# A change to a kernel

A Trainium2 kernel in Tile. Each change is traced through the code before it is run; then its result is given, and at the end why.

## The inputs

From the reference program:

~~~python
D_MODEL = 1024
BATCH = 1
SEQ = 1024
DEPTH = 2
N_A_LAYERS = DEPTH // 2
N_B_LAYERS = DEPTH - N_A_LAYERS
GLA_HEADS = 4
GLA_DK = D_MODEL // 2
GLA_DV = D_MODEL
GLA_HK = GLA_DK // GLA_HEADS
GLA_HV = GLA_DV // GLA_HEADS
GLA_GATE_RANK = 16
GLA_GATE_NORM = 16.0
GLA_CHUNK = 64
DIFF_HEADS = 8
DIFF_HD = D_MODEL // (2 * DIFF_HEADS)
DIFF_VD = 2 * DIFF_HD
DIFF_QK = DIFF_HEADS * 2 * DIFF_HD
DIFF_V = DIFF_HEADS * DIFF_VD
Q_BLOCK = 128
ROPE_THETA = 10000.0
D_FF = 2816
CONV_WIDTH = 3
EPS = 1e-6
kernel_name = 'yoco_gla_diffattn_convffn'
_drawn_inputs = setup_inputs
def setup_inputs(seed: int = 0) -> dict:
    key = jax.random.key(seed)
    ks = jax.random.split(key, 24)
    def nrm(k, shape, scale):
        return jax.random.normal(k, shape, jnp.float32) * scale
    def gain(k, shape):
        return 1.0 + 0.02 * jax.random.normal(k, shape, jnp.float32)
    D = D_MODEL
    return {
        'x': nrm(ks[0], (BATCH, SEQ, D), 1.0),
        'attn_norm_w': gain(ks[1], (DEPTH, D)),
        'ffn_norm_w': gain(ks[2], (DEPTH, D)),
        'gla_w_qkvg': nrm(ks[3], (N_A_LAYERS, D, 2 * GLA_DK + 2 * GLA_DV), D ** -0.5),
        'gla_w_gk1': nrm(ks[4], (N_A_LAYERS, D, GLA_GATE_RANK), D ** -0.5),
        'gla_w_gk2': nrm(ks[5], (N_A_LAYERS, GLA_GATE_RANK, GLA_DK), GLA_GATE_RANK ** -0.5),
        'gla_b_gk': nrm(ks[6], (N_A_LAYERS, GLA_DK), 0.1),
        'gla_onorm_w': gain(ks[7], (N_A_LAYERS, GLA_HV)),
        'gla_w_o': nrm(ks[8], (N_A_LAYERS, GLA_DV, D), GLA_DV ** -0.5),
        'kv_norm_w': gain(ks[9], (D,)),
        'w_kv': nrm(ks[10], (D, DIFF_QK + DIFF_V), D ** -0.5),
        'diff_w_q': nrm(ks[11], (N_B_LAYERS, D, DIFF_QK), D ** -0.5),
        'diff_lambda': nrm(ks[12], (N_B_LAYERS, 4, DIFF_HD), 0.1),
        'diff_subln_w': gain(ks[13], (N_B_LAYERS, DIFF_VD)),
        'diff_w_o': nrm(ks[14], (N_B_LAYERS, DIFF_V, D), DIFF_V ** -0.5),
        'ffn_w_in': nrm(ks[15], (DEPTH, D, 2 * D_FF), D ** -0.5),
        'ffn_conv_w': nrm(ks[16], (DEPTH, CONV_WIDTH, 2 * D_FF), CONV_WIDTH ** -0.5),
        'ffn_conv_b': nrm(ks[17], (DEPTH, 2 * D_FF), 0.02),
        'ffn_w_out': nrm(ks[18], (DEPTH, D_FF, D), D_FF ** -0.5),
        'final_norm_w': gain(ks[19], (D,)),
    }
def setup_inputs(seed=0):
    import zlib
    import numpy as np
    out = dict(_drawn_inputs(seed))
    spreads = {}
    factors = {'ffn_norm_w': 2.716,
     'gla_onorm_w': 3.798,
     'kv_norm_w': 3.954,
     'diff_subln_w': 5.78,
     'final_norm_w': 2.83}
    for name, (base, spread) in spreads.items():
        noise = np.random.default_rng([zlib.crc32(name.encode()), seed]).standard_normal(out[name].shape)
        drawn = base * np.exp(spread * noise) if base else spread * noise
        out[name] = __import__('jax').numpy.asarray(drawn.astype(out[name].dtype))
    for name, factor in factors.items():
        out[name] = (out[name] * factor).astype(out[name].dtype)
    return out
~~~

## The kernel

This version passes the check below. Parts that the changes do not touch are left out, as marked.

~~~python
import math
from collections import deque
from contextlib import ExitStack
import concourse.bass as bass
import concourse.tile as tile
from concourse import mybir
from concourse._compat import with_exitstack
F32 = mybir.dt.float32
F32R = mybir.dt.float32r
BF16 = mybir.dt.bfloat16
AF = mybir.ActivationFunctionType
ALU = mybir.AluOpType
AX = mybir.AxisListType
P = 128
S = 1024
D = 1024
ND = D // P
NB = S // P
HALF = 512
EPS = 1e-6
GH, GK, GV, GR = 4, 128, 256, 16
AH, HD, VD = 8, 64, 128
DFF = 2816
NF = DFF // P
NSLOT = 43
LAM_INIT = 0.8 - 0.6 * math.exp(-0.3 * 1)
NEG = -3.0e38
G_ATTN0, G_FFN0, G_FFN1, G_KV, G_ATTN1, G_FINAL = range(6)
@with_exitstack
def trunk(
    ctx: ExitStack,
    tc: tile.TileContext,
    xT: bass.AP,
    gains: bass.AP,
    gk1: bass.AP,
    gk2: bass.AP,
    bgk: bass.AP,
    onorm: bass.AP,
    w_gla: bass.AP,
    w_go: bass.AP,
# ... lines 41 to 43 left out
    w_v: bass.AP,
    w_k: bass.AP,
    w_q: bass.AP,
    lam_p: bass.AP,
    subln: bass.AP,
    w_do: bass.AP,
    cos_t: bass.AP,
    sin_t: bass.AP,
# ... lines 52 to 54 left out
):
    nc = tc.nc
    PE, ACT, DVE, POOL = nc.tensor, nc.scalar, nc.vector, nc.gpsimd
    const = ctx.enter_context(tc.tile_pool(name="const", bufs=1))
    up = ctx.enter_context(tc.tile_pool(name="up", bufs=NSLOT))
    sm = ctx.enter_context(tc.tile_pool(name="sm", bufs=3))
    pp = ctx.enter_context(tc.tile_pool(name="pp", bufs=8, space=bass.MemoryType.PSUM))
    dram = ctx.enter_context(tc.tile_pool(name="dram", bufs=1, space=bass.MemoryType.DRAM))
    count = [0]
    def uid(s):
        count[0] += 1
        return f"{s}_{count[0]}"
    def U(name, dt=F32):
        return up.tile([P, 1026], dt, tag="u", name=uid(name))[:, 0:1024]
    def rawtile(name):
        return up.tile([P, 1024], F32, tag="raw", name=uid(name), bufs=4)
    def PS(name):
        return pp.tile([P, 512], F32, tag="p", name=uid(name))
    def H(hf):
        return slice(hf * HALF, (hf + 1) * HALF)
    def tt(eng, o, a, b, op):
        eng.tensor_tensor(out=o, in0=a, in1=b, op=op)
    def stt(eng, o, a, s, b, op0, op1):
        eng.scalar_tensor_tensor(out=o, in0=a, scalar=s, in1=b, op0=op0, op1=op1)
    def lo_of(eng, lo, x, hi, scale=1.0):
        stt(eng, lo, x, scale, hi.bitcast(F32), ALU.mult, ALU.subtract)
    ctx.enter_context(tc.manual_schedule(engines={PE.engine, ACT.engine, nc.sync.engine}))
    ACT.preload_act_table_set("natural_log_exp_and_others")
    gains_sb = const.tile([P, 6, ND], F32, name="gains_sb")
    nc.sync.dma_start(gains_sb, gains.rearrange("p (g d) -> p g d", g=6))
    ones = const.tile([P, P], F32, name="ones")
    POOL.memset(ones, 1.0)
    nhalf = const.tile([P, NB], F32, name="nhalf")
    POOL.memset(nhalf, -0.5)
    def gain(g, d):
        return gains_sb[:, g, d:d + 1]
    plan = []
    for c in range(1):
        plan.append((gk1, None))
    for hd in range(GH):
        for j in range(6):
            plan.append((w_gla[hd * 6 + j], None))
    for d in range(ND):
        plan.append((w_go[d], None))
    def plan_ffn(l):
        for i in range(NF):
            plan.append((w_in[l, i], None))
            plan.append((w_in[l, NF + i], None))
            if i % 2 == 0 and 2 <= i <= NF - 4:
                plan.append((w_out[l, i - 2], None))
                plan.append((w_out[l, i - 1], None))
        for f in range(NF - 4, NF):
            plan.append((w_out[l, f], None))
    plan_ffn(0)
    for c in range(2):
        for j in range(4):
            plan.append((w_v[c * 4 + j], (G_KV, 2 * j, 2)))
    for h in range(AH):
        plan.append((w_k[h], (G_KV, 0, 8)))
        plan.append((w_q[h], (G_ATTN1, 0, 8)))
    for h in range(AH):
        plan.append((w_do[h], None))
    plan_ffn(1)
    loaded, ready = deque(), deque()
    nxt = [0]
    LOADS = 3
    AHEAD = 2
    def emit_load():
        src, g = plan[nxt[0]]
        nxt[0] += 1
        raw = rawtile("raw")
        nc.sync.dma_start(raw, src)
        loaded.append((raw, g))
    def emit_split(eng=DVE):
        if not loaded:
            emit_load()
        raw, g = loaded.popleft()
        hi = U("wh", F32R)
        lo = U("wl", F32R)
        if g is not None:
            gi, k0, nk = g
            rv = raw.rearrange("p (k n) -> p k n", k=nk)
            gb = gains_sb[:, gi, k0:k0 + nk].unsqueeze(2).broadcast_to([P, nk, 1024 // nk])
            tt(DVE, rv, rv, gb, ALU.mult)
        ACT.activation(hi, raw, AF.Copy)
        if eng is POOL:
            tt(POOL, lo, raw, hi.bitcast(F32), ALU.subtract)
        else:
            lo_of(DVE, lo, raw, hi)
        ready.append((hi, lo))
    def prefetch(n, eng=DVE):
        while len(ready) < n and (loaded or nxt[0] < len(plan)):
            emit_split(eng)
        while nxt[0] < len(plan) and len(loaded) + len(ready) < max(n, LOADS):
            emit_load()
    def take():
        prefetch(1)
        r = ready.popleft()
        prefetch(AHEAD)
        return r
    def proj_half(w, X, hf, ps=None, ks=range(ND)):
        wh, wl = (t.rearrange("p (k n) -> p k n", k=ND) for t in w)
        o = PS("pf") if ps is None else ps
        for k in ks:
            xh, xl = X[k]
            PE.matmul(o, wh[:, k], xh[:, H(hf)], start=(k == 0), stop=False)
            PE.matmul(o, wl[:, k], xh[:, H(hf)], start=False, stop=False)
            PE.matmul(o, wh[:, k], xl[:, H(hf)], start=False, stop=(k == ND - 1))
        return o
    def proj_F(w, X):
        return [proj_half(w, X, hf) for hf in range(2)]
    def rsqrt_small(y, ssq_ps, n, width, eps=None):
        m = sm.tile([P, NB], F32, tag="rs_m", name=uid("rs_m"))[:, 0:width]
        t = sm.tile([P, NB], F32, tag="rs_t", name=uid("rs_t"))[:, 0:width]
        y0 = sm.tile([P, NB], F32, tag="rs_y", name=uid("rs_y"))[:, 0:width]
# ... lines 170 to 176 left out
        DVE.tensor_scalar(out=t, in0=t, scalar1=-0.5, scalar2=1.5, op0=ALU.mult, op1=ALU.add)
        tt(DVE, y, y0, t, ALU.mult)
    def bcast_rows(col8, hf):
        ps = PS("rb")
        for b in range(4):
            c = col8[:, 4 * hf + b:4 * hf + b + 1]
            PE.matmul(ps[:, b * P:(b + 1) * P], c.broadcast_to([P, P]), ident, start=True, stop=True)
        return ps
    def split(x, scale=1.0, eng=DVE):
        xh = U("xh", F32R)
        xl = U("xl", F32R)
        ACT.activation(xh, x, AF.Copy, scale=scale)
        if eng is POOL:
            tt(POOL, xl, x, xh.bitcast(F32), ALU.subtract)
        else:
            lo_of(DVE, xl, x, xh, scale)
        return xh, xl
    class Norm:
        def __init__(self, g=None, want_split=True):
            self.X, self.n, self.g, self.want = [], 0, g, want_split
        def add(self, x):
            d = self.n
            self.n += 1
            if self.want:
                self.X.append(split(x, scale=1.0 if self.g is None else gain(self.g, d)))
            if d == 0:
                self.acc = U("ssq")
                ACT.activation(self.acc, x, AF.Square)
            else:
                sq = U("sq")
                ACT.activation(sq, x, AF.Square)
                tt(POOL if d < ND - 1 else DVE, self.acc, self.acc, sq, ALU.add)
        def finish1(self):
            st = PS("st")
            for b in range(NB):
                PE.matmul(st[:, b:b + 1], self.acc[:, b * P:(b + 1) * P], ones[:, 0:1], start=True, stop=True)
            self.rtok = sm.tile([P, NB], F32, tag="rtok", name=uid("rtok"), bufs=2)
            rsqrt_small(self.rtok, st[:, 0:NB], D, NB)
        def finish2(self):
            self.rbc = U("rbc")
            for hf in range(2):
                DVE.tensor_copy(self.rbc[:, H(hf)], bcast_rows(self.rtok, hf))
    nm = Norm(G_ATTN0)
    for d in range(ND):
        t = U("x")
        nc.sync.dma_start(t, xT[d])
        if d == 0:
            prefetch(1)
        nm.add(t)
    X = nm.X
    tps = proj_F(take(), X)
    ident = const.tile([P, P], F32, name="ident")
    nc.sync.dma_start(ident, ident_t)
    g2raw = U("g2raw")[:, 0:512]
    nc.sync.dma_start(g2raw, gk2)
    g2h = const.tile([P, 512], F32R, name="g2h")
    ACT.activation(g2h, g2raw, AF.Copy)
    lo_of(DVE, g2h[64:96], g2raw[64:96], g2h[64:96])
    bgk_sb = const.tile([P, GH], F32, name="bgk_sb")
    nc.sync.dma_start(bgk_sb, bgk)
    on_bc = const.tile([P, GV], F32, name="on_bc")
    nc.sync.dma_start(on_bc, onorm)
    qscale = GK ** -0.5
    inv = 1.0 / 16.0
    def blocks(t):
        return t.rearrange("p (b t) -> p b t", t=P)
    class Decay:
        def __init__(self, hd):
            self.hd = hd
        def gate(self):
            bias = bgk_sb[:, self.hd:self.hd + 1]
            ab = U("ab")
            self.mn = U("mn")
            for hf in range(2):
                gp = PS("gp")
                PE.matmul(gp, g2h[:, self.hd * P:(self.hd + 1) * P], T[:, H(hf)], start=True, stop=True)
                ACT.activation(ab[:, H(hf)], gp, AF.Abs, bias=bias)
                DVE.tensor_scalar(out=self.mn[:, H(hf)], in0=gp, scalar1=bias, scalar2=0.0, op0=ALU.add, op1=ALU.min)
            ACT.activation(ab, ab, AF.Exp, scale=-1.0)
            ACT.activation(ab, ab, AF.Ln, bias=1.0)
            tt(POOL, self.mn, self.mn, ab, ALU.subtract)
        def scan(self):
            b = self.b = U("b")
            for n in range(NB):
                tk = slice(n * P, (n + 1) * P)
                DVE.tensor_tensor_scan(out=b[:, tk], data0=ones, data1=self.mn[:, tk], initial=0.0,
                                       op0=ALU.mult, op1=ALU.add)
            self.dm = U("dm")
            tt(POOL, blocks(self.dm), blocks(b), blocks(b)[:, :, 63:64].broadcast_to([P, NB, P]), ALU.subtract)
        def exps(self):
            self.ep = U("ep")
            ACT.activation(self.ep, self.dm, AF.Exp, scale=inv)
            ACT.activation(self.dm, self.dm, AF.Exp, scale=-inv)
            ACT.activation(self.b, self.b, AF.Exp, scale=inv)
            self.dec = sm.tile([P, NB], F32, tag="dec", name=uid("dec"), bufs=2)
            DVE.tensor_copy(self.dec, blocks(self.b)[:, :, P - 1])
    class Head:
        def __init__(self, hd):
            self.hd = hd
            self.V = [U("v"), U("v")]
            self.W = [U("wg"), U("wg")]
            self.og, self.a, self.ssq = {}, {}, {}
            self.st = None
        def q(self, hf):
            if hf == 0:
                self.w = take()
                self.qps = []
            self.qps.append(proj_half(self.w, X, hf))
        def q_out(self):
            self.qr = U("qr")
            for hf in range(2):
                tt(DVE, self.qr[:, H(hf)], self.qps[hf], nm.rbc[:, H(hf)], ALU.mult)
        def k(self, hf):
            if hf == 0:
                self.w = take()
                self.kps = []
            else:
                prefetch(3)
            self.kps.append(proj_half(self.w, X, hf))
        def k_out(self):
            self.km = U("kr")
            for hf in range(2):
                tt(DVE, self.km[:, H(hf)], self.kps[hf], nm.rbc[:, H(hf)], ALU.mult)
            del self.kps, self.qps, self.w
        def decayed(self, dk):
            self.dec = dk.dec
            tt(DVE, self.km, self.km, dk.dm, ALU.mult)
            self.qm = U("qm")
            stt(DVE, self.qm, self.qr, qscale, dk.ep, ALU.mult, ALU.mult)
            self.ke = U("ke")
            tt(POOL, blocks(self.ke), blocks(self.km), blocks(dk.ep)[:, :, P - 1:P].broadcast_to([P, NB, P]), ALU.mult)
            stt(DVE, self.qr, self.qr, qscale, dk.b, ALU.mult, ALU.mult)
            self.qi = self.qr
        def vg(self, n):
# ... lines 311 to 328 left out
            sg = sm.tile([P, GV], F32, tag="t256", name=uid("sg"), bufs=6)
# ... lines 330 to 334 left out
        def scores(self, n):
            tk = slice(n * P, (n + 1) * P)
            wk = PS("wk")
            PE.matmul(wk[:, 0:P], self.km[:, tk], self.qm[:, tk], start=True, stop=True)
            if n < NB - 1:
                PE.transpose(wk[:, P:2 * P], self.ke[:, tk], ident)
            sc = sm.tile([P, P], F32, tag="t128", name=uid("sc"), bufs=5)
            ACT.activation(sc, wk[:, 0:P], AF.Copy)
            POOL.affine_select(out=sc, in_=sc, pattern=[[1, P]], compare_op=ALU.is_ge, fill=0.0, base=0,
                               channel_multiplier=-1)
            ket = None
            if n < NB - 1:
                ket = sm.tile([P, P], F32, tag="t128", name=uid("ket"), bufs=5)
                DVE.tensor_copy(ket, wk[:, P:2 * P])
            self.a[n] = sc, ket, wk
        def outputs(self, n):
# ... lines 351 to 362 left out
            if n < NB - 1:
                s = sm.tile([P, GV], F32, tag="t256", name=uid("state"), bufs=6)
# ... lines 365 to 369 left out
            if i == 0:
                self.ssq[j] = sm.tile([P, NB], F32, tag="ossq", name=uid("ossq"), bufs=2)
            junk = sm.tile([P, GV], F32, tag="t256", name=uid("junk"), bufs=6)
# ... lines 373 to 375 left out
        def norm(self, j):
            ro = sm.tile([P, NB], F32, tag="ro", name=uid("ro"), bufs=2)
            rsqrt_small(ro[:, 0:4], self.ssq[j][:, 0:4], GV, 4)
            for i in range(4):
                w = self.W[j][:, i * GV:(i + 1) * GV]
                ACT.activation(w, w, AF.Copy, scale=ro[:, i:i + 1])
        def turn(self, j):
            og = self.og[j] = U("og")
            for e in range(2):
                tp = PS("tp")
                for i in range(4):
                    PE.transpose(tp[:, i * P:(i + 1) * P], self.W[j][:, i * GV + e * P:i * GV + (e + 1) * P], ident)
                DVE.tensor_copy(og[:, H(e)], tp)
    od = [dram.tile([P, 2, S], F32, name=f"od{i}") for i in range(GH - 1)]
    def spill(hd, head, j):
        if hd < GH - 1:
            nc.sync.dma_start(od[hd][:, :, H(j)], head.og.pop(j).rearrange("p (e t) -> p e t", e=2))
    decs = [Decay(hd) for hd in range(GH)]
    hds = [None] * GH
    def begin(hd):
        hds[hd] = Head(hd)
    side = {}
    def after(hd, u, f, *a):
        side.setdefault(12 * hd + u, []).append((f, a))
    def gate_rank():
        tf = U("tf")
        for hf in range(2):
            tt(DVE, tf[:, H(hf)], tps[hf], nm.rbc[:, H(hf)], ALU.mult)
        ACT.activation(T, tf, AF.Copy)
        lo_of(DVE, T[32:64], tf[32:64], T[32:64])
    T = U("T", F32R)
# ... lines 407 to 414 left out
        def call(name, *a, hd=hd):
            getattr(hds[hd], name)(*a)
# ... lines 417 to 431 left out
    def run_side(u):
        for f, a in side.pop(u, ()):
            f(*a)
# ... lines 435 to 445 left out
    h, O = [], []
    nf = Norm(G_FFN0)
# ... lines 448 to 472 left out
        for hf in range(2):
# ... lines 474 to 479 left out
    cv = const.tile([P, 2, 2 * NF, 4], F32, name="cv")
    nc.sync.dma_start(cv, conv.rearrange("p (l f c) -> p l f c", l=2, c=4))
    def ffn(l, nm, nxt_norm):
        X = nm.X
        m = {}
        def conv_tile(f, pt):
            ut = up.tile([P, 1026], F32, tag="u", name=uid("u"))
            POOL.memset(ut[:, 0:2], 0.0)
            c = U("c")
            for hf in range(2):
                s0 = hf * HALF
                tt(DVE, ut[:, 2 + s0:2 + s0 + HALF], pt[hf], nm.rbc[:, H(hf)], ALU.mult)
            ACT.activation(c, ut[:, 2:2 + S], AF.Identity, scale=cv[:, l, f, 2:3], bias=cv[:, l, f, 3:4])
            stt(DVE, c, ut[:, 1:1 + S], cv[:, l, f, 1:2], c, ALU.mult, ALU.add)
            stt(DVE, c, ut[:, 0:S], cv[:, l, f, 0:1], c, ALU.mult, ALU.add)
            return c
        def inp(i):
# ... lines 497 to 514 left out
            m[i] = (mh, ml)
        def out_unit(ws, fs, d, hf):
            o = PS("out")
            wd = slice(d * P, (d + 1) * P)
            for j, f in enumerate(fs):
                wh, wl = ws[j]
                mh, ml = m[f]
                PE.matmul(o, wh[:, wd], mh[:, H(hf)], start=(j == 0), stop=False)
                PE.matmul(o, wl[:, wd], mh[:, H(hf)], start=False, stop=False)
                PE.matmul(o, wh[:, wd], ml[:, H(hf)], start=False, stop=(j == len(fs) - 1))
            tt(DVE, h[d][:, H(hf)], o, h[d][:, H(hf)], ALU.add)
        def outp_final(fs):
# ... lines 527 to 537 left out
            fin.finish2(1)
        def outp(fs, last=False):
            ws = [take() for _ in fs]
            for d in range(ND):
                if last and d == 2:
                    prefetch(4)
                for hf in range(2):
                    out_unit(ws, fs, d, hf)
                if last:
                    nxt_norm.add(h[d])
            for f in fs:
                del m[f]
        for i in range(NF):
            inp(i)
            if i % 2 == 0 and 2 <= i <= NF - 4:
                outp([i - 2, i - 1])
        outp([NF - 4, NF - 3])
        if nxt_norm is None:
            outp_final([NF - 2, NF - 1])
        else:
            outp([NF - 2, NF - 1], last=True)
    nkv = Norm()
    ffn(0, nf, nkv)
    lp = U("lp")[:, 0:4 * HD].rearrange("p (a d) -> p a d", a=4)
    nc.sync.dma_start(lp, lam_p.rearrange("p (a d) -> p a d", a=4))
    sub_sb = const.tile([P, 1], F32, name="sub_sb")
    nc.sync.dma_start(sub_sb, subln)
    maskb = const.tile([P, P], BF16, name="maskb")
    identb = const.tile([P, P], BF16, name="identb")
    DVE.tensor_copy(identb, ident)
    mraw = U("mraw")[:, 0:P]
    nc.sync.dma_start(mraw, maskb_t)
    DVE.tensor_copy(maskb, mraw)
    X = nkv.X
    ls = sm.tile([P, 2], F32, tag="ls", name="ls", bufs=1)
    lj = U("lj")[:, 0:2 * HD].rearrange("p (a d) -> p a d", a=2)
    for j in range(2):
        tt(DVE, lj[:, j], lp[:, 2 * j], lp[:, 2 * j + 1], ALU.mult)
    DVE.tensor_reduce(out=ls, in_=lj, axis=AX.X, op=ALU.add)
    le = sm.tile([P, 2], F32, tag="le", name="le", bufs=1)
    ACT.activation(le, ls, AF.Exp)
    nlam = const.tile([P, 1], F32, name="nlam")
    tt(DVE, nlam, le[:, 1:2], le[:, 0:1], ALU.subtract)
    DVE.tensor_scalar(out=nlam, in0=nlam, scalar1=-LAM_INIT, scalar2=None, op0=ALU.add)
    sub_w = const.tile([P, 1], F32, name="sub_w")
    DVE.tensor_scalar(out=sub_w, in0=sub_sb, scalar1=1.0 - LAM_INIT, scalar2=None, op0=ALU.mult)
    vd = [dram.tile([NB, P, 512], F32, name=f"vd{c}") for c in range(2)]
    kd = [dram.tile([P, S], F32, name=f"kd{i}") for i in range(AH)]
    qd = [dram.tile([P, S], F32, name=f"qd{i}") for i in range(AH)]
    def v_block(c, n, ws):
        vp = PS("vp")
        tk = slice(n * P, (n + 1) * P)
        for k in range(ND):
            xh, xl = X[k]
            wh = ws[k // 2][0][:, H(k % 2)]
            wl = ws[k // 2][1][:, H(k % 2)]
            PE.matmul(vp, xh[:, tk], wh, start=(k == 0), stop=False)
            PE.matmul(vp, xh[:, tk], wl, start=False, stop=False)
            PE.matmul(vp, xl[:, tk], wh, start=False, stop=(k == ND - 1))
        return vp
    def v_out(c, n, vp):
        vt = U("vt")[:, 0:512]
        ACT.activation(vt, vp, AF.Copy, scale=nkv.rtok[:, n:n + 1])
        nc.sync.dma_start(vd[c][n], vt)
    for c in range(2):
        ws = [take() for _ in range(4)]
        pend = []
        for n in range(NB):
            pend.append((c, n, v_block(c, n, ws)))
            if c == 0 and n == 0:
                nkv.finish1()
            if c == 0 and n == 2:
                nkv.finish2()
            if c == 1 or n >= 2:
                while pend:
                    v_out(*pend.pop(0))
    del ws, pend
    cosr = U("cosr")
    sinr = U("sinr")
    nc.sync.dma_start(cosr, cos_t)
    nc.sync.dma_start(sinr, sin_t)
    tt(POOL, cosr, cosr, nkv.rbc, ALU.mult)
    tt(POOL, sinr, sinr, nkv.rbc, ALU.mult)
    def rope_tile(dst, sc):
        w = take()
        xsb = U("xsb")
        y = U("y")
        for hf, ps in enumerate(proj_F(w, X)):
            ACT.activation(xsb[:, H(hf)], ps, AF.Copy, scale=sc)
            stt(DVE, y[:, H(hf)], ps, sc, cosr[:, H(hf)], ALU.mult, ALU.mult)
        xw = U("xw")
        for q in range(4):
            t = q ^ 1
            nc.sync.dma_start(xw[q * 32:(q + 1) * 32], xsb[t * 32:(t + 1) * 32])
        tt(POOL, xw, xw, sinr, ALU.mult)
        tt(DVE, y, y, xw, ALU.add)
        nc.sync.dma_start(dst, y)
    class Attn:
        def __init__(self, hh):
            self.KS, self.QH, self.QL = [], [], []
            self.p, self.ah, self.al = {}, {}, {}
            self.hh, self.raw = hh, deque()
        def load(self, j):
            r = rawtile("st")
            if j < 4:
                src = (kd if j % 2 == 0 else qd)[self.hh][(j // 2) * HD:(j // 2 + 1) * HD]
                nc.sync.dma_start(r[0:HD], src)
                nc.sync.dma_start(r[HD:P], src)
            else:
                e = (self.hh % 4) * VD
                nc.sync.dma_start(r.rearrange("p (b e) -> p b e", e=VD),
                                  vd[self.hh // 4].rearrange("b p e -> p b e")[:, :, e:e + VD])
            self.raw.append(r)
        def stack(self, j, eng=POOL):
            r = self.raw.popleft()
            hi = U("sh", F32R)
            ACT.activation(hi, r, AF.Copy)
            if j in (0, 2):
                tt(eng, hi[HD:P], r[HD:P], hi[HD:P].bitcast(F32), ALU.subtract)
                self.KS.append(hi)
                return
            lo = U("sl", F32R)
            tt(eng, lo, r, hi.bitcast(F32), ALU.subtract)
            if j == 4:
                self.vh, self.vl = hi, lo
            else:
                self.QH.append(hi)
                self.QL.append(lo)
        def begin(self):
            self.osb = U("osb")
            self.ss = sm.tile([P, NB], F32, tag="ss", name=uid("ss"), bufs=2)
            self.s2 = sm.tile([P, NB], F32, tag="s2", name=uid("s2"), bufs=2)
        def scores(self, i):
            L = (i + 1) * P
            qs = slice(i * P, (i + 1) * P)
            nch = 2 if L > HALF else 1
            mx = sm.tile([P, 2, 2], F32, tag="mx", name=uid("mx"))
            sums = sm.tile([P, 2, 2], F32, tag="sums", name=uid("sums"))
            es = []
            for c in range(2):
                sps = []
                for t in range(nch):
                    sp = PS("sp")
                    sps.append(sp)
                    l = min(L - t * HALF, HALF)
                    n = max(l, 256)
                    ks = self.KS[c][:, t * HALF:t * HALF + n]
                    diag = t == nch - 1
                    PE.matmul(sp[:, 0:n], self.QH[c][:, qs], ks, start=True, stop=False)
                    PE.matmul(sp[:, 0:n], self.QL[c][:, qs], ks, start=False, stop=not diag)
                    if diag:
                        PE.matmul(sp[:, l - P:l], identb, maskb, start=False, stop=True)
                    DVE.reduce_max(mx[:, c, t:t + 1], sp[:, 0:l], axis=AX.X, negate=True)
                if nch == 2:
                    tt(DVE, mx[:, c, 0:1], mx[:, c, 0:1], mx[:, c, 1:2], ALU.min)
                e = U("e")
                for t in range(nch):
                    l = min(L - t * HALF, HALF)
                    ACT.activation(e[:, t * HALF:t * HALF + l], sps[t][:, 0:l], AF.Exp, bias=mx[:, c, 0:1],
                                   accum_out=sums[:, c, t:t + 1])
                es.append(e)
            self.p[i] = es, sums
        def combine(self, i):
            L = (i + 1) * P
            es, sums = self.p[i]
            if L > HALF:
                tt(DVE, sums[:, :, 0], sums[:, :, 0], sums[:, :, 1], ALU.add)
            rc = sm.tile([P, 2], F32, tag="rc", name=uid("rc"))
            DVE.reciprocal(rc[:, 0:1], sums[:, 1, 0:1])
            stt(DVE, rc[:, 1:2], sums[:, 0, 0:1], nlam, rc[:, 0:1], ALU.mult, ALU.mult)
            stt(DVE, es[0][:, 0:L], es[1][:, 0:L], rc[:, 1:2], es[0][:, 0:L], ALU.mult, ALU.add)
            stt(DVE, self.s2[:, i:i + 1], sums[:, 0, 0:1], EPS, sums[:, 0, 0:1], ALU.mult, ALU.mult)
        def turn(self, i):
            p, j = divmod(i, 2)
            if j == 0:
                nt = (2 * p + 2 + 3) // 4
                self.ah[p] = [U("ah", F32R) for _ in range(nt)]
                self.al[p] = [U("al", F32R) for _ in range(nt)]
                c0 = ((2 * p + 1) % 4) * 256
                for t in (self.ah[p][-1], self.al[p][-1]):
                    POOL.memset(t[:, c0:c0 + P].bitcast(F32), 0.0)
            a = self.p.pop(i)[0][0]
            for t in range((i + 4) // 4):
                nbk = min(4, i + 1 - 4 * t)
                tp = PS("tp")
                for b in range(nbk):
                    kb = 4 * t + b
                    PE.transpose(tp[:, b * P:(b + 1) * P], a[:, kb * P:(kb + 1) * P], ident)
                src = tp[:, 0:nbk * P].rearrange("p (b q) -> p b q", q=P)
                dh = self.ah[p][t].rearrange("p (b q) -> p b q", q=256)[:, 0:nbk, j * P:(j + 1) * P]
                dl = self.al[p][t].rearrange("p (b q) -> p b q", q=256)[:, 0:nbk, j * P:(j + 1) * P]
                ACT.activation(dh, src, AF.Copy)
                lo_of(DVE, dl, src, dh)
        def values(self, p):
            pv = PS("pv")
            nk = 2 * p + 2
            ah, al = self.ah.pop(p), self.al.pop(p)
            for kb in range(nk):
                t, c0 = kb // 4, (kb % 4) * 256
                vs = slice(kb * VD, (kb + 1) * VD)
                PE.matmul(pv[:, 0:256], self.vh[:, vs], ah[t][:, c0:c0 + 256], start=(kb == 0), stop=False)
                PE.matmul(pv[:, 0:256], self.vl[:, vs], ah[t][:, c0:c0 + 256], start=False, stop=False)
                PE.matmul(pv[:, 0:256], self.vh[:, vs], al[t][:, c0:c0 + 256], start=False, stop=(kb == nk - 1))
            sq = sm.tile([P, 256], F32, tag="t256", name=uid("osq"), bufs=6)
            ACT.activation(sq, pv[:, 0:256], AF.Square)
            ACT.activation(self.osb[:, p * 256:(p + 1) * 256], pv[:, 0:256], AF.Copy)
            self.sq = sq
        def squares(self, p):
            st = PS("sv")
            for j in range(2):
                PE.matmul(st[:, j:j + 1], self.sq[:, j * P:(j + 1) * P], ones[:, 0:1], start=True, stop=True)
            DVE.tensor_copy(self.ss[:, 2 * p:2 * p + 2], st[:, 0:2])
        def norm(self):
            self.ro = sm.tile([P, NB], F32, tag="ro", name=uid("ro"), bufs=2)
            rsqrt_small(self.ro, self.ss, VD, NB, self.s2)
        def finish(self):
            for hf in range(2):
                stt(DVE, self.osb[:, H(hf)], self.osb[:, H(hf)], sub_w, bcast_rows(self.ro, hf), ALU.mult, ALU.mult)
            return split(self.osb, eng=POOL)
    on = {}
    fill = deque()
    n1 = Norm(G_FFN1)
    def wo_unit(ws, hs, d, hf, last):
        wd = slice(d * P, (d + 1) * P)
        o = PS("dwo")
        sl = H(hf)
        for j, q in enumerate(hs):
            wh, wl = ws[j]
            a, b = on[q]
            PE.matmul(o, wh[:, wd], a[:, sl], start=(j == 0), stop=False)
            PE.matmul(o, wl[:, wd], a[:, sl], start=False, stop=False)
            PE.matmul(o, wh[:, wd], b[:, sl], start=False, stop=(j == 1))
        tt(DVE, h[d][:, sl], o, h[d][:, sl], ALU.add)
        if hf == 1:
            if last:
                n1.add(h[d])
            if d == ND - 1:
                for q in hs:
                    del on[q]
    heads = {0: Attn(0)}
    steps = AH * NB
    def step(s):
        if 0 <= s + 3 < steps:
            a, i = divmod(s + 3, NB)
            if i == 0:
                heads[a].begin()
            heads[a].scores(i)
            if a + 1 < AH:
                if i == 0:
                    heads[a + 1] = Attn(a + 1)
                if i < 5:
                    heads[a + 1].load(i)
                if 2 <= i < 7:
                    heads[a + 1].stack(i - 2)
        if 0 <= s + 2 < steps:
            a, i = divmod(s + 2, NB)
            heads[a].combine(i)
            if a % 2 == 1 and i >= 6:
                prefetch(i - 5, POOL)
        if 0 <= s < steps:
            a, i = divmod(s, NB)
            heads[a].turn(i)
        if 0 <= s - 2 < steps:
            a, i = divmod(s - 2, NB)
            if i % 2 == 1:
                heads[a].values(i // 2)
        if 0 <= s - 3 < steps:
            a, i = divmod(s - 3, NB)
            if i % 2 == 1:
                heads[a].squares(i // 2)
            if i == NB - 1:
                heads[a].norm()
        if 0 <= s - 4 < steps:
            a, i = divmod(s - 4, NB)
            if i == NB - 1:
                on[a] = heads.pop(a).finish()
        if 0 <= s - 6 < steps:
            a, i = divmod(s - 6, NB)
            if i == NB - 1 and a % 2 == 1:
                hs = (a - 1, a)
                ws = [take(), take()]
                for d in range(ND):
                    for hf in range(2):
                        fill.append((ws, hs, d, hf, a == AH - 1))
        if fill:
            wo_unit(*fill.popleft())
    AHEAD = 1
    for hh in range(AH):
        if 2 <= hh <= 6:
            heads[0].load(hh - 2)
        if 3 <= hh <= 7:
            heads[0].stack(hh - 3, DVE)
        rope_tile(kd[hh], 1.0)
        if hh == AH - 1:
            step(-3)
        rope_tile(qd[hh], HD ** -0.5)
        if hh == AH - 1:
            step(-2)
    del X, cosr, sinr, nkv
    AHEAD = 0
    for s in range(-1, steps + 7):
        step(s)
    AHEAD = 2
    while fill:
        wo_unit(*fill.popleft())
    class Final:
        def __init__(self):
            self.hg = [U("hg") for _ in range(ND)]
            self.acc = U("fssq")
        def add(self, d, hf):
            x = h[d][:, H(hf)]
            a = self.acc[:, H(hf)]
            if d == 0:
                ACT.activation(a, x, AF.Square)
            else:
                sq = U("fsq")[:, 0:HALF]
                ACT.activation(sq, x, AF.Square)
                tt(DVE, a, a, sq, ALU.add)
            ACT.activation(self.hg[d][:, H(hf)], x, AF.Copy, scale=gain(G_FINAL, d))
        def finish1(self, hf):
            st = PS("st")
            for b in range(4):
                c = hf * HALF + b * P
                PE.matmul(st[:, b:b + 1], self.acc[:, c:c + P], ones[:, 0:1], start=True, stop=True)
            self.rt = sm.tile([P, NB], F32, tag="rtok", name=uid("rtok"), bufs=2)
            rsqrt_small(self.rt[:, 4 * hf:4 * hf + 4], st[:, 0:4], D, 4)
        def finish2(self, hf):
            rbc = U("rbc")[:, 0:HALF]
            DVE.tensor_copy(rbc, bcast_rows(self.rt, hf))
            for d in range(ND):
                o = self.hg[d][:, H(hf)]
                tt(POOL if d % 3 == 2 else DVE, o, o, rbc, ALU.mult)
                nc.sync.dma_start(out[d][:, H(hf)], o)
    ffn(1, n1, None)
def _layout(inputs):
    import numpy as np
    f = {k: np.asarray(v) for k, v in inputs.items()}
    a = {}
    c = np.ascontiguousarray
    a["xT"] = c(f["x"][0].T.reshape(ND, P, S))
    def pd(v):
        return v.reshape(-1, P).T
    a["gains"] = c(np.concatenate([pd(f["attn_norm_w"][0]), pd(f["ffn_norm_w"][0]), pd(f["ffn_norm_w"][1]),
                                   pd(f["kv_norm_w"]), pd(f["attn_norm_w"][1]), pd(f["final_norm_w"])], axis=1))
    def kt(w, k0=0, nk=ND):
        return w.reshape(ND, P, -1)[k0:k0 + nk].transpose(1, 0, 2).reshape(P, -1)
    g1 = f["gla_w_gk1"][0]
    pad = np.zeros((D, P), np.float32)
# ... lines 886 to 892 left out
    a["gk2"] = c(pad)
    a["bgk"] = c(f["gla_b_gk"][0].reshape(GH, P).T)
    a["onorm"] = c(np.broadcast_to(f["gla_onorm_w"][0][None], (P, GV)))
    w = f["gla_w_qkvg"][0]
    ch = []
    for hd in range(GH):
        ch.append(kt(w[:, hd * GK:(hd + 1) * GK]))
        ch.append(kt(w[:, 512 + hd * GK:512 + (hd + 1) * GK]))
        vg = np.concatenate([w[:, 1024 + hd * GV:1024 + (hd + 1) * GV], w[:, 2048 + hd * GV:2048 + (hd + 1) * GV]], axis=1)
        for j in range(4):
            ch.append(kt(vg, 2 * j, 2))
    a["w_gla"] = c(np.stack(ch))
    def cols(w):
        return c(np.stack([kt(w[:, i * P:(i + 1) * P]) for i in range(w.shape[1] // P)]))
    a["w_go"] = cols(f["gla_w_o"][0])
    a["w_in"] = c(np.stack([cols(f["ffn_w_in"][l]) for l in range(2)]))
    cw = np.concatenate([f["ffn_conv_w"], f["ffn_conv_b"][:, None]], axis=1)
    a["conv"] = c(cw.reshape(2, 4, 2 * NF, P).transpose(3, 0, 2, 1).reshape(P, -1))
    a["w_out"] = c(f["ffn_w_out"].reshape(2, NF, P, D))
    wkv = f["w_kv"]
    a["w_v"] = c(np.stack([kt(wkv[:, 1024 + g * 512:1024 + (g + 1) * 512], 2 * j, 2) for g in range(2) for j in range(4)]))
    a["w_k"] = cols(wkv[:, :1024])
    a["w_q"] = cols(f["diff_w_q"][0])
    a["lam_p"] = c(np.broadcast_to(f["diff_lambda"][0].reshape(1, -1), (P, 4 * HD)))
    a["subln"] = c(f["diff_subln_w"][0][:, None])
    a["w_do"] = c(f["diff_w_o"][0].reshape(AH, P, D))
    freq = (10000.0 ** (-np.arange(0, HD, 2, dtype=np.float64) / HD)).astype(np.float32)
    ang = (np.arange(S, dtype=np.float32)[None, :] * freq[:, None]).astype(np.float64)
    co = np.cos(ang).astype(np.float32)
    si = np.sin(ang).astype(np.float32)
    a["cos_t"] = c(np.concatenate([co, co, co, co]))
    a["sin_t"] = c(np.concatenate([-si, si, -si, si]))
    a["ident_t"] = np.eye(P, dtype=np.float32)
    a["maskb_t"] = np.where(np.arange(P)[None, :] > np.arange(P)[:, None], np.float32(NEG), np.float32(0)).astype(np.float32)
    return a
_INS = ["xT", "gains", "gk1", "gk2", "bgk", "onorm", "w_gla", "w_go", "w_in", "conv", "w_out", "w_v", "w_k", "w_q",
        "lam_p", "subln", "w_do", "cos_t", "sin_t", "ident_t", "maskb_t"]
def kernel(**inputs):
    import numpy as np
    import concourse.bacc as _bacc
    from concourse.bass_utils import run_bass_kernel_spmd as _run
    a = _layout(inputs)
    nc = _bacc.Bacc("TRN2", target_bir_lowering=False, num_devices=1)
    arrays, args = {}, []
    for name in _INS:
        arrays[f"in_{name}"] = a[name]
        args.append(nc.dram_tensor(f"in_{name}", a[name].shape, mybir.dt.from_np(a[name].dtype),
                                   kind="ExternalInput").ap())
    args.append(nc.dram_tensor("out_0", (ND, P, S), F32, kind="ExternalOutput").ap())
    with tile.TileContext(nc) as tc:
        trunk(tc, *args)
    r = _run(nc, [arrays], core_ids=[0])
    o = np.asarray(r.results[0]["out_0"])
    return np.ascontiguousarray(o.reshape(D, S).T)[None]
~~~

## The check

Each version is built for the chip and then run in the instruction-level simulator with its race detector on. The run must end, and the outputs must be finite and agree with the reference within bounds. A version can fail by a data race, a semaphore race, a deadlock, NaN or inf, wrong values, a read of memory that it has not written, or a refusal by the build. The simulator fills memory that was never written with NaN and refuses most reads of bytes that still belong to an earlier tile. Tile gives a tile its slot at its first write; tiles of one tag take their slots in the order in which the code first writes them, while other ready work may be reordered; a deadlock over slots is found when the kernel is built.

## Change 1, to the kernel above

~~~diff
--- before.py
+++ after.py
@@ -22,7 +22,7 @@
 AH, HD, VD = 8, 64, 128
 DFF = 2816
 NF = DFF // P
-NSLOT = 43
+NSLOT = 44
 LAM_INIT = 0.8 - 0.6 * math.exp(-0.3 * 1)
 NEG = -3.0e38
 G_ATTN0, G_FFN0, G_FFN1, G_KV, G_ATTN1, G_FINAL = range(6)
@@ -106,14 +106,17 @@
         for f in range(NF - 4, NF):
             plan.append((w_out[l, f], None))
     plan_ffn(0)
-    for c in range(2):
+    def plan_v(c):
         for j in range(4):
             plan.append((w_v[c * 4 + j], (G_KV, 2 * j, 2)))
-    for h in range(AH):
-        plan.append((w_k[h], (G_KV, 0, 8)))
-        plan.append((w_q[h], (G_ATTN1, 0, 8)))
-    for h in range(AH):
-        plan.append((w_do[h], None))
+    plan_v(0)
+    for hh in range(AH):
+        plan.append((w_k[hh], (G_KV, 0, 8)))
+        plan.append((w_q[hh], (G_ATTN1, 0, 8)))
+        if hh == 1:
+            plan_v(1)
+    for d in range(ND):
+        plan.append((w_do[d], None))
     plan_ffn(1)
     loaded, ready = deque(), deque()
     nxt = [0]
@@ -229,12 +232,12 @@
     nc.sync.dma_start(ident, ident_t)
     g2raw = U("g2raw")[:, 0:512]
     nc.sync.dma_start(g2raw, gk2)
-    g2h = const.tile([P, 512], F32R, name="g2h")
+    g2h = U("g2h", F32R)[:, 0:512]
     ACT.activation(g2h, g2raw, AF.Copy)
     lo_of(DVE, g2h[64:96], g2raw[64:96], g2h[64:96])
     bgk_sb = const.tile([P, GH], F32, name="bgk_sb")
     nc.sync.dma_start(bgk_sb, bgk)
-    on_bc = const.tile([P, GV], F32, name="on_bc")
+    on_bc = U("on_bc")[:, 0:GV]
     nc.sync.dma_start(on_bc, onorm)
     qscale = GK ** -0.5
     inv = 1.0 / 16.0
@@ -599,32 +602,44 @@
         vt = U("vt")[:, 0:512]
         ACT.activation(vt, vp, AF.Copy, scale=nkv.rtok[:, n:n + 1])
         nc.sync.dma_start(vd[c][n], vt)
-    for c in range(2):
-        ws = [take() for _ in range(4)]
-        pend = []
-        for n in range(NB):
-            pend.append((c, n, v_block(c, n, ws)))
-            if c == 0 and n == 0:
-                nkv.finish1()
-            if c == 0 and n == 2:
-                nkv.finish2()
-            if c == 1 or n >= 2:
-                while pend:
-                    v_out(*pend.pop(0))
-    del ws, pend
+    vws = {}
+    def v_unit(c, n):
+        if n == 0:
+            vws[c] = [take() for _ in range(4)]
+        vp = v_block(c, n, vws[c])
+        if n == NB - 1:
+            del vws[c]
+        return vp
+    pend = []
+    for n in range(NB):
+        pend.append((0, n, v_unit(0, n)))
+        if n == 0:
+            nkv.finish1()
+        if n == 2:
+            nkv.finish2()
+        if n >= 2:
+            while pend:
+                v_out(*pend.pop(0))
+    del pend, h
     cosr = U("cosr")
     sinr = U("sinr")
     nc.sync.dma_start(cosr, cos_t)
     nc.sync.dma_start(sinr, sin_t)
     tt(POOL, cosr, cosr, nkv.rbc, ALU.mult)
     tt(POOL, sinr, sinr, nkv.rbc, ALU.mult)
-    def rope_tile(dst, sc):
-        w = take()
-        xsb = U("xsb")
-        y = U("y")
-        for hf, ps in enumerate(proj_F(w, X)):
-            ACT.activation(xsb[:, H(hf)], ps, AF.Copy, scale=sc)
-            stt(DVE, y[:, H(hf)], ps, sc, cosr[:, H(hf)], ALU.mult, ALU.mult)
+    rp = {}
+    def rope_unit(dst, sc, hf):
+        if hf == 0:
+            rp["w"] = take()
+            rp["xsb"] = U("xsb")
+            rp["y"] = U("y")
+        xsb, y = rp["xsb"], rp["y"]
+        ps = proj_half(rp["w"], X, hf)
+        ACT.activation(xsb[:, H(hf)], ps, AF.Copy, scale=sc)
+        stt(DVE, y[:, H(hf)], ps, sc, cosr[:, H(hf)], ALU.mult, ALU.mult)
+        if hf == 0:
+            return
+        rp.clear()
         xw = U("xw")
         for q in range(4):
             t = q ^ 1
@@ -632,6 +647,8 @@
         tt(POOL, xw, xw, sinr, ALU.mult)
         tt(DVE, y, y, xw, ALU.add)
         nc.sync.dma_start(dst, y)
+    def kq_units(hh):
+        return [(rope_unit, dst, sc, hf) for dst, sc in ((kd[hh], 1.0), (qd[hh], HD ** -0.5)) for hf in range(2)]
     class Attn:
         def __init__(self, hh):
             self.KS, self.QH, self.QL = [], [], []
@@ -753,93 +770,118 @@
         def finish(self):
             for hf in range(2):
                 stt(DVE, self.osb[:, H(hf)], self.osb[:, H(hf)], sub_w, bcast_rows(self.ro, hf), ALU.mult, ALU.mult)
-            return split(self.osb, eng=POOL)
-    on = {}
-    fill = deque()
-    n1 = Norm(G_FFN1)
-    def wo_unit(ws, hs, d, hf, last):
-        wd = slice(d * P, (d + 1) * P)
-        o = PS("dwo")
-        sl = H(hf)
-        for j, q in enumerate(hs):
-            wh, wl = ws[j]
-            a, b = on[q]
-            PE.matmul(o, wh[:, wd], a[:, sl], start=(j == 0), stop=False)
-            PE.matmul(o, wl[:, wd], a[:, sl], start=False, stop=False)
-            PE.matmul(o, wh[:, wd], b[:, sl], start=False, stop=(j == 1))
-        tt(DVE, h[d][:, sl], o, h[d][:, sl], ALU.add)
-        if hf == 1:
-            if last:
-                n1.add(h[d])
-            if d == ND - 1:
-                for q in hs:
-                    del on[q]
+    osp = [dram.tile([P, S], F32, name=f"osp{i}") for i in range(AH - 1)]
+    def v_fill(n):
+        v_out(1, n, v_unit(1, n))
+    fill = {a: [] for a in range(AH)}
+    for a in range(AH - 1):
+        fill[a] += kq_units(a + 1)
+    for a, ns in ((0, (0, 1, 2)), (1, (3, 4, 5)), (2, (6, 7))):
+        fill[a] += [(v_fill, n) for n in ns]
+    for f, *args in kq_units(0):
+        f(*args)
     heads = {0: Attn(0)}
+    for j in range(4):
+        heads[0].load(j)
+        heads[0].stack(j, DVE)
     steps = AH * NB
-    def step(s):
-        if 0 <= s + 3 < steps:
-            a, i = divmod(s + 3, NB)
-            if i == 0:
-                heads[a].begin()
-            heads[a].scores(i)
-            if a + 1 < AH:
-                if i == 0:
-                    heads[a + 1] = Attn(a + 1)
-                if i < 5:
-                    heads[a + 1].load(i)
-                if 2 <= i < 7:
-                    heads[a + 1].stack(i - 2)
+    h, O, O7 = [], [], []
+    AHEAD = 1
+    def residual():
+        for xh, xl in X:
+            t = U("h")
+            tt(POOL, t, xh.bitcast(F32), xl.bitcast(F32), ALU.add)
+            h.append(t)
+        X.clear()
+    def o_load(k):
+        t = rawtile("osr")
+        nc.sync.dma_start(t, osp[k])
+        O.append(split(t))
+    wo = {}
+    def wo_part(d, hf, ks):
+        if d not in wo:
+            wo[d] = [take(), None, None]
+        w = wo[d]
+        w[1 + hf] = proj_half(w[0], O, hf, w[1 + hf], ks)
+    def do_fill(a, n):
+        for f, *args in fill[a][:n]:
+            f(*args)
+        del fill[a][:n]
+    for s in range(-2, steps + 4):
+        a2, i2 = divmod(s + 2, NB)
         if 0 <= s + 2 < steps:
-            a, i = divmod(s + 2, NB)
+            if i2 == 0:
+                heads[a2].begin()
+                if a2 > 0:
+                    heads[a2].load(4)
+            heads[a2].scores(i2)
+            if i2 == 1:
+                if a2 == 0:
+                    heads[0].load(4)
+                heads[a2].stack(4)
+            if a2 + 1 < AH:
+                if i2 == 5:
+                    heads[a2 + 1] = Attn(a2 + 1)
+                    heads[a2 + 1].load(0)
+                    heads[a2 + 1].load(1)
+                if i2 == 7:
+                    heads[a2 + 1].stack(0, DVE)
+                    heads[a2 + 1].load(2)
+                    heads[a2 + 1].stack(1)
+                    heads[a2 + 1].load(3)
+                    heads[a2 + 1].stack(2, DVE)
+                    heads[a2 + 1].stack(3)
+            nf = len(fill[a2])
+            do_fill(a2, -(-nf // (NB - i2)))
+            if a2 == AH - 2 and i2 == NB - 1:
+                residual()
+            if a2 == AH - 1:
+                if i2 < 4:
+                    o_load(i2)
+                else:
+                    wo_part(0, i2 % 2, [2 * (i2 // 6), 2 * (i2 // 6) + 1])
+        if 0 <= s + 1 < steps:
+            a, i = divmod(s + 1, NB)
             heads[a].combine(i)
-            if a % 2 == 1 and i >= 6:
-                prefetch(i - 5, POOL)
+        if 0 <= s - 1 < steps:
+            a, i = divmod(s - 1, NB)
+            if i % 2 == 1:
+                heads[a].values(i // 2)
         if 0 <= s < steps:
             a, i = divmod(s, NB)
             heads[a].turn(i)
         if 0 <= s - 2 < steps:
             a, i = divmod(s - 2, NB)
             if i % 2 == 1:
-                heads[a].values(i // 2)
-        if 0 <= s - 3 < steps:
-            a, i = divmod(s - 3, NB)
-            if i % 2 == 1:
                 heads[a].squares(i // 2)
             if i == NB - 1:
                 heads[a].norm()
-        if 0 <= s - 4 < steps:
-            a, i = divmod(s - 4, NB)
+        if 0 <= s - 3 < steps:
+            a, i = divmod(s - 3, NB)
             if i == NB - 1:
-                on[a] = heads.pop(a).finish()
-        if 0 <= s - 6 < steps:
-            a, i = divmod(s - 6, NB)
-            if i == NB - 1 and a % 2 == 1:
-                hs = (a - 1, a)
-                ws = [take(), take()]
-                for d in range(ND):
+                heads[a].finish()
+                if a < AH - 1:
+                    nc.sync.dma_start(osp[a], heads.pop(a).osb)
+                else:
+                    O7.append(split(heads.pop(a).osb))
+        if s >= steps:
+            for k in range(4 + s - steps, min(5 + s - steps, AH - 1)):
+                o_load(k)
+                for hf in range(2):
+                    wo_part(0, hf, [k])
+                if k == AH - 2:
                     for hf in range(2):
-                        fill.append((ws, hs, d, hf, a == AH - 1))
-        if fill:
-            wo_unit(*fill.popleft())
-    AHEAD = 1
-    for hh in range(AH):
-        if 2 <= hh <= 6:
-            heads[0].load(hh - 2)
-        if 3 <= hh <= 7:
-            heads[0].stack(hh - 3, DVE)
-        rope_tile(kd[hh], 1.0)
-        if hh == AH - 1:
-            step(-3)
-        rope_tile(qd[hh], HD ** -0.5)
-        if hh == AH - 1:
-            step(-2)
-    del X, cosr, sinr, nkv
-    AHEAD = 0
-    for s in range(-1, steps + 7):
-        step(s)
+                        wo_part(1, hf, range(AH - 1))
     AHEAD = 2
-    while fill:
-        wo_unit(*fill.popleft())
+    O += O7
+    n1 = Norm(G_FFN1)
+    for d in range(ND):
+        for hf in range(2):
+            wo_part(d, hf, range(AH - 1 if d < 2 else 0, AH))
+            tt(DVE, h[d][:, H(hf)], wo[d][1 + hf], h[d][:, H(hf)], ALU.add)
+        del wo[d]
+        n1.add(h[d])
+    del O, O7
     class Final:
         def __init__(self):
             self.hg = [U("hg") for _ in range(ND)]
@@ -915,7 +957,7 @@
     a["w_q"] = cols(f["diff_w_q"][0])
     a["lam_p"] = c(np.broadcast_to(f["diff_lambda"][0].reshape(1, -1), (P, 4 * HD)))
     a["subln"] = c(f["diff_subln_w"][0][:, None])
-    a["w_do"] = c(f["diff_w_o"][0].reshape(AH, P, D))
+    a["w_do"] = cols(f["diff_w_o"][0])
     freq = (10000.0 ** (-np.arange(0, HD, 2, dtype=np.float64) / HD)).astype(np.float32)
     ang = (np.arange(S, dtype=np.float32)[None, :] * freq[:, None]).astype(np.float64)
     co = np.cos(ang).astype(np.float32)
~~~

### Trace

1. Hunks in order.
- `NSLOT` goes 43 to 44 (tag "u", SBUF).
- `plan` is reordered: v0, k0, q0, k1, q1, v1, k2, ..., then `w_do` by output column.
- `g2h` and `on_bc` move from `const` to tag "u".
- The second V pass becomes `v_unit` calls, and `h` is deleted.
- `rope_tile` becomes `rope_unit`, one half per call (`rp`, tags "u" and "p").
- The attention loop is rebuilt. Rope and V units fill the steps, head outputs go to DRAM `osp`, `residual()` rebuilds `h` from `X`, and `wo_part` does the output projection.
- `_layout` packs `w_do` with `cols`.

2. Space. 1026*4 = 4104 B, padded to 4128; 44 slots = 181,632. Raw tiles: 4*4096 = 16,384. Printed const tiles: about 3,296. Tags t256 and t128: 6,144 + 2,560. Small sm tags: about 1,024. Total about 211,040, against about 208 KiB. The move of `g2h` and `on_bc` frees 3,072 of the 4,128 added. On the printed tiles it fits, narrowly.

3. Does the weight order match the takes? `v_unit(0, 0)` takes four and `kq_units(0)` takes k0, q0. `fill[0]` takes k1, q1 and then, in `v_fill(0)`, v1's four. `fill[1]` takes k2, q2. That is the plan's order. Then eight `w_do` tiles, one per `wo_part` d. With `cols`, `wh[:, k]` is the k-th row block of column block d, as `proj_half` needs.

4. Are kd and qd written before `load`? Head 0's fill has 7 units: ceil(7/8)=1, ceil(6/7)=1, and so on, one per step. The four rope units run at i2=0..3 and `load(0)`, `load(1)` come at i2=5. With 6 or 4 units it is still one per step. vd[1] finishes at head 2, i2=5, and head 4 reads it later. Closed by the `do_fill` arithmetic.

5. Values. `nkv = Norm()` splits at scale 1, so `xh + xl` restores h up to the rounding of lo. `del h` precedes the rebinding `h, O, O7 = [], [], []`, and `out_unit` reads the new list. `nf` is overwritten only after `ffn(0, nf, nkv)`. The `wo_part` ranges for d=0 are pairs 0..3, then 4, 5, 6, then 7: start at k=0, stop at k=7. These close.

6. Raw slots (4). With `AHEAD = 1` one pair is ready and two raws are loaded. `load(0)` and `load(1)` make four. At i2=7 each stack frees one before the next load. This fits.

7. Slots of tag "u". `ctx.enter_context(tc.manual_schedule(engines={PE.engine, ACT.engine, nc.sync.engine}))` keeps PE, ACT and SP in written order; DVE and POOL may run ahead. Standing load in head 1: `X` 16, `cosr` and `sinr` 2, and `vws[1]` 8 (taken at head 0, i2=4, and dropped at head 2, i2=5 by `del vws[c]`). That is 26.

8. A trip with `vws[1]`: head 0, i2=6. 26 + ready pair 2 + head 8 + `osb` 1 + es(5) 2 + es0(4) 1 + ah/al of p=1 2 = 42. The two new e tiles give 44, and `vt` would be 45. Question: stuck? `combine(5)` is on DVE, needs no slot of this tag and reads finished tiles, so it may run early and release es[1]. That escape is real, so this point fits.

9. Head 1, i2=0 (head 0's s=6). Before `scores(0)`: 26 + ready 2 + head 1's stacks 6 + head 0's vh, vl 2 + `osb` 1 + es0(6), es0(7) 2 + ah/al of p=2 4 = 43. e0 makes 44 and e1 waits. PE is not held by ACT here: it may run the fill's matmuls and `values(2)`, whose operands exist, releasing the four ah/al. The step goes on.

10. Same step, onward. `rope_unit(kd[2], 1.0, 0)` pops k2, splits q2 (2 slots) and first writes `xsb` and `y` (2). `turn(6)` opens p=3: `nt = (2 * p + 2 + 3) // 4` = 2, so four ah/al tiles. Grant every run-ahead: `turn(6)` transposes release es0(6); PE runs `scores(1)` and k2's second half, releasing k2's pair; `turn(7)` transposes release es0(7), using at most 7 of 8 PSUM slots; DVE runs head 1's `combine(0)`, releasing es[1]. Live then: 26 + q2 pair 2 + stacks 6 + vh, vl 2 + `osb` 1 + `xsb`, `y` 2 + es0(0) 1 + ah/al 4 = 44. Just full.

11. Next ACT write in order: head 1's `scores(1)` at i2=1, `ACT.activation(e[...` into a new e: the 45th. What could release one of the 44?
- ah/al p=3: their last readers are the `values(3)` matmuls at i2=2. Those need `turn(7)`'s `ACT.activation(dh, src, AF.Copy)`, which is behind this exp on ACT.
- vh, vl: also `values(3)`.
- `osb`: still read by `finish`.
- `xsb`: its second half is an ACT write behind the exp. `y`: needs `xw`, which is filled from that half.
- es0(0): its `turn(0)` transposes follow `values(3)` on PE.
- Stacks: needed by `scores` through i=7.
- q2 pair: its second half is at i2=3, behind `values(3)` on PE.
- `cosr`, `sinr`, `X`, `vws[1]`: read by units of later steps.
None can be released without the blocked exp.

12. Is an entry overcounted? `KS` keeps one tile each (j=0, 2) and `QH`, `QL` two each: 6. Head 1's `osb` is not yet written and not counted. Head 1's vh, vl come from `stack(4)`, after the exp, so the same stretch asks for still more: a second e, two v tiles and `xw`, all before `values(3)`. The shortage is thus several slots and not one. Left-out lines (`outputs`, `inp`) belong to other phases and could only hold more slots.

13. Remaining places, briefly. `rtok` of `nkv` is read until head 2, before n1's. `finish` writes `osb`, and the SP store or ACT split reads it afterwards through tracked accesses. `residual` at head 6, i2=7 follows the last reader of `X`.

14. Weighing. No wrong value, race or unwritten read shows in the printed lines. The slot cycle at head 1, i2=1 is met at scheduling, whatever order DVE and POOL choose, as long as ACT and PE keep written order. The forecast is a deadlock over the slots of tag "u", found when the kernel is built. The doubt lies in how strictly the manual schedule orders ACT.

Verdict before the run: it deadlocks (chance of passing: 20 in 100).

### Result

The version deadlocked.

~~~text
DeadlockException: Deadlock detected!
Tile e_1454_9154 (needed by I-9155, InstActivation from kernel.py::713) is waiting for a slot of tag 'u' of pool 'up' (bufs=44); all of that tag's slots are held by ah_1445_9128, ah_1446_9129, al_1447_9130, al_1448_9131, cosr_1265_8271, e_1433_9055, osb_1293_8452, sh_1313_8520, sh_1414_9001, sh_1416_9007, sh_1419_9014, sh_1420_9017, sinr_1266_8272, sl_1314_8522, sl_1417_9009, sl_1421_9019, wh_1324_8580, wh_1352_8718, wh_1355_8725, wh_1358_8732, wh_1436_9064, wl_1325_8581, wl_1353_8719, wl_1356_8726, wl_1359_8733, wl_1437_9065, xh_1188_7780, xh_1193_7802, xh_1203_7837, xh_1208_7860, xh_1213_788 [cut]
If the tiles on a line above must be live at the same time, raise bufs= for their tag or give some of them another tag.
  line 984, in kernel: with tile.TileContext(nc) as tc:
~~~

## Trying a fix

Steps 10 and 11 found this. The message shows their count: `e_1454` waits, while 44 slots hold four ah/al, `cosr`, `sinr`, `osb_1293`, `e_1433`; the cut list also shows five wh and five wl, namely `vws[1]` and the ready pair. `vws[1]` must end before head 1.

~~~diff
--- before.py
+++ after.py
@@ -775,9 +775,9 @@
         v_out(1, n, v_unit(1, n))
     fill = {a: [] for a in range(AH)}
-    for a in range(AH - 1):
+    fill[0] += [(v_fill, n) for n in range(2, NB)]
+    for a in range(1, AH - 1):
         fill[a] += kq_units(a + 1)
-    for a, ns in ((0, (0, 1, 2)), (1, (3, 4, 5)), (2, (6, 7))):
-        fill[a] += [(v_fill, n) for n in ns]
-    for f, *args in kq_units(0):
+    AHEAD = 1
+    for f, *args in kq_units(0) + kq_units(1) + [(v_fill, 0), (v_fill, 1)]:
         f(*args)
     heads = {0: Attn(0)}
@@ -787,5 +787,4 @@
     steps = AH * NB
     h, O, O7 = [], [], []
-    AHEAD = 1
     def residual():
         for xh, xl in X:
~~~

The takes keep the plan's order. Six V units fill head 0's steps 0 to 5, so `vws[1]` frees its eight slots before head 1's stacks are written. The head boundary then peaks near 43 of 44 at i2=2, before `values(3)`. Setting `AHEAD = 1` earlier avoids a second ready pair in head 0. SBUF is unchanged. Risks are the one-slot margin there and the untested output-projection tail, where PE must run ahead to release `O`. Chance of passing: 77 in 100.

The patched version passed the check.

The pass bears out that ending the second V pass's weights before head 1's stacks are written is enough, and that the output-projection tail builds. It does not show that nothing less would do, so the "must" in the text before the patch is stricter than the run shows. It was not run on a chip. The patch cures the fault and keeps six V units among the steps. It gives up the overlap of head 1's rope units and two V units with head 0, and leaves head 0's last two steps without fill. The moved `AHEAD = 1` was not tested alone, so its need is unproven.

## Why change 1 failed

Tag `u` has a fixed number of slots and `manual_schedule` keeps PE, ACT and SP in written order. A new tile whose first write is on ACT therefore deadlocks when every release waits for ACT work behind it. In the original kernel both V passes ended before the attention loop, so their weights were never live beside attention tiles of two heads.

On a chip. The build stops while the instructions are being ordered, so no program exists and nothing reaches a chip.

The trace in hindsight. The forecast was right, and steps 10 and 11 decided it. The result settles step 14's doubt: the ordering of ACT is strict enough. The patch kept the slot count at 44 and took the eight tiles of `vws[1]` away from the point of the deadlock. The passing run therefore fits step 12, but it does not measure how many slots were short. Step 2's space sum rested on printed tiles; both versions have the same tiles and slots, and the patched version built. `xsb` and `y` among the holders remain inferred.

To carry over. When work is moved into a loop that already nearly fills a tag's slots, add the moved work's long-lived tiles (here eight weight tiles) to the live count at every step where they are live, head boundaries included. Check whether the next in-order write can get a slot without waiting on work behind itself.
